# Attention weighing with the high and low probability halves in one matmul, and a paired-tile pool carved out of the half-slot pool

A Trainium2 kernel in Tile, reviewed for correctness before it was run.

## The reference

~~~python
import jax, jax.numpy as jnp
from jax import lax
import numpy as np
D_MODEL = 1024
BATCH = 1
SEQ = 1024
DEPTH = 2
A_HEADS = 4
A_KEY_DIM = 128
A_VAL_DIM = 128
A_KEY_WIDTH = A_HEADS * A_KEY_DIM
A_WIDTH = A_HEADS * A_VAL_DIM
HGRN_CHUNK = 64
B_WIDTH = D_MODEL - A_WIDTH
B_BLOCKS = 8
B_BLOCK_DIM = B_WIDTH // B_BLOCKS
B_CONV = 4
RG_C = 8.0
C_HEADS = 16
C_HEAD_DIM = D_MODEL // C_HEADS
Q_BLOCK = 128
D_FF = 2816
FFN_CONV = 3
EPS = 1e-6
N_EVEN = (DEPTH + 1) // 2
N_ODD = DEPTH // 2
EVEN_SIZES = (A_KEY_WIDTH, A_KEY_WIDTH, A_WIDTH, A_WIDTH, B_WIDTH, B_WIDTH)
EVEN_IN = sum(EVEN_SIZES)
ODD_SIZES = (D_MODEL, D_MODEL, D_MODEL, C_HEADS)
ODD_IN = sum(ODD_SIZES)
kernel_name = 'hybrid_hgrn2_rglru_fox_convffn'
def rms_norm(x, gain):
    xf = x.astype(jnp.float32)
    y = xf * lax.rsqrt(jnp.mean(xf * xf, axis=-1, keepdims=True) + EPS)
    return (y * gain.astype(jnp.float32)).astype(x.dtype)
def split_cols(t, sizes):
    return jnp.split(t, list(np.cumsum(sizes)[:-1]), axis=-1)
def causal_dwconv(x, w, b):
    K, C = w.shape
    y = lax.conv_general_dilated(x, w[:, None, :].astype(x.dtype), window_strides=(1,),
                                 padding=[(K - 1, 0)], dimension_numbers=('NWC', 'WIO', 'NWC'),
                                 feature_group_count=C)
    return y + b.astype(x.dtype)
def hgrn2_mix(q, f_logit, v, g, lb, norm_gain):
    Bsz, T, _ = q.shape
    N = T // HGRN_CHUNK
    def heads(t, d):
        return t.reshape(Bsz, N, HGRN_CHUNK, A_HEADS, d).transpose(0, 3, 1, 2, 4)
    forget = lb + (1.0 - lb) * jax.nn.sigmoid(f_logit.astype(jnp.float32))
    qh = heads(jax.nn.silu(q.astype(jnp.float32)), A_KEY_DIM)
    kh = heads(1.0 - forget, A_KEY_DIM)
    bcum = jnp.cumsum(heads(jnp.log(forget), A_KEY_DIM), axis=3)
    vh = heads(v.astype(jnp.float32), A_VAL_DIM)
    b_last = bcum[:, :, :, -1:]
    q_dec = qh * jnp.exp(bcum)
    scores = jnp.einsum('bhnck,bhnsk->bhncs', q_dec, kh * jnp.exp(-bcum))
    causal = jnp.tril(jnp.ones((HGRN_CHUNK, HGRN_CHUNK), dtype=bool))
    scores = jnp.where(causal, scores, 0.0)
    o_intra = jnp.einsum('bhncs,bhnsv->bhncv', scores, vh)
    chunk_upd = jnp.einsum('bhnck,bhncv->bhnkv', kh * jnp.exp(b_last - bcum), vh)
    chunk_dec = jnp.exp(b_last[:, :, :, 0])
    def step(S, inp):
        dec, upd = inp
        return dec[..., None] * S + upd, S
    S0 = jnp.zeros((Bsz, A_HEADS, A_KEY_DIM, A_VAL_DIM), jnp.float32)
    _, S_prev = lax.scan(step, S0, (jnp.moveaxis(chunk_dec, 2, 0), jnp.moveaxis(chunk_upd, 2, 0)))
    S_prev = jnp.moveaxis(S_prev, 0, 2)
    o = o_intra + jnp.einsum('bhnck,bhnkv->bhncv', q_dec, S_prev)
    o = o.transpose(0, 2, 3, 1, 4).reshape(Bsz, T, A_HEADS, A_VAL_DIM)
    o = o * lax.rsqrt(jnp.mean(o * o, axis=-1, keepdims=True) + EPS)
    o = o * norm_gain.astype(jnp.float32).reshape(A_HEADS, A_VAL_DIM)
    return o.reshape(Bsz, T, A_WIDTH) * jax.nn.sigmoid(g.astype(jnp.float32))
def block_diag(x, w, b):
    xb = x.reshape(x.shape[0], x.shape[1], B_BLOCKS, B_BLOCK_DIM)
    return jnp.einsum('btni,nij->btnj', xb, w.astype(jnp.float32)).reshape(x.shape) + b.astype(jnp.float32)
def rglru_mix(x_br, y_br, conv_w, conv_b, wa, ba, wx, bx, lam):
    xf = causal_dwconv(x_br, conv_w, conv_b).astype(jnp.float32)
    r = jax.nn.sigmoid(block_diag(xf, wa, ba))
    i = jax.nn.sigmoid(block_diag(xf, wx, bx))
    log_a = -RG_C * r * jax.nn.softplus(-lam.astype(jnp.float32))
    a = jnp.exp(log_a)
    u = jnp.sqrt(-jnp.expm1(2.0 * log_a)) * (i * xf)
    def combine(left, right):
        a1, b1 = left
        a2, b2 = right
        return a1 * a2, a2 * b1 + b2
    _, h = lax.associative_scan(combine, (a, u), axis=1)
    return h * jax.nn.gelu(y_br.astype(jnp.float32))
def fox_attention(q, k, v, f_logit):
    Bsz, T, _ = q.shape
    def heads(t):
        return t.astype(jnp.float32).reshape(Bsz, T, C_HEADS, C_HEAD_DIM).transpose(0, 2, 1, 3)
    qh = heads(q) * (C_HEAD_DIM ** -0.5)
    kh, vh = heads(k), heads(v)
    c = jnp.cumsum(jax.nn.log_sigmoid(f_logit.astype(jnp.float32)), axis=1).transpose(0, 2, 1)
    outs = []
    for blk in range(T // Q_BLOCK):
        s0 = blk * Q_BLOCK
        end = s0 + Q_BLOCK
        logits = jnp.einsum('bhqd,bhkd->bhqk', qh[:, :, s0:end], kh[:, :, :end])
        logits = logits + c[:, :, s0:end, None] - c[:, :, None, :end]
        mask = (s0 + jnp.arange(Q_BLOCK))[:, None] >= jnp.arange(end)[None, :]
        p = jax.nn.softmax(jnp.where(mask, logits, -jnp.inf), axis=-1)
        outs.append(jnp.einsum('bhqk,bhkd->bhqd', p, vh[:, :, :end]))
    o = jnp.concatenate(outs, axis=2)
    return o.transpose(0, 2, 1, 3).reshape(Bsz, T, D_MODEL)
def conv_ffn(x, w_up, conv_w, conv_b, w_down):
    hid = causal_dwconv(x @ w_up, conv_w, conv_b)
    gate, val = jnp.split(hid, 2, axis=-1)
    return (jax.nn.gelu(gate) * val) @ w_down
def setup_inputs(seed: int = 0) -> dict:
    key = jax.random.key(seed)
    ks = jax.random.split(key, 20)
    f32 = jnp.float32
    nrm = jax.random.normal
    a0 = jax.random.uniform(ks[11], (N_EVEN, B_WIDTH), f32, 0.9 ** (1.0 / RG_C), 0.999 ** (1.0 / RG_C))
    return {
        'x': nrm(ks[0], (BATCH, SEQ, D_MODEL), f32),
        'norm_gains': 1.0 + 0.1 * nrm(ks[1], (DEPTH, 4, D_MODEL), f32),
        'even_w_in': nrm(ks[2], (N_EVEN, D_MODEL, EVEN_IN), f32) * D_MODEL ** -0.5,
        'hgrn_lb_logits': 0.1 * nrm(ks[3], (DEPTH + 1, A_KEY_WIDTH), f32),
        'hgrn_norm': 1.0 + 0.1 * nrm(ks[4], (N_EVEN, A_WIDTH), f32),
        'rg_conv_w': nrm(ks[5], (N_EVEN, B_CONV, B_WIDTH), f32) * B_CONV ** -0.5,
        'rg_conv_b': 0.01 * nrm(ks[6], (N_EVEN, B_WIDTH), f32),
        'rg_wa': nrm(ks[7], (N_EVEN, B_BLOCKS, B_BLOCK_DIM, B_BLOCK_DIM), f32) * B_BLOCK_DIM ** -0.5,
        'rg_ba': 0.01 * nrm(ks[8], (N_EVEN, B_WIDTH), f32),
        'rg_wx': nrm(ks[9], (N_EVEN, B_BLOCKS, B_BLOCK_DIM, B_BLOCK_DIM), f32) * B_BLOCK_DIM ** -0.5,
        'rg_bx': 0.01 * nrm(ks[10], (N_EVEN, B_WIDTH), f32),
        'rg_lambda': jnp.log(a0) - jnp.log1p(-a0),
        'even_w_out': nrm(ks[12], (N_EVEN, A_WIDTH + B_WIDTH, D_MODEL), f32) * (A_WIDTH + B_WIDTH) ** -0.5,
        'odd_w_in': nrm(ks[13], (N_ODD, D_MODEL, ODD_IN), f32) * D_MODEL ** -0.5,
        'fox_f_bias': jax.random.uniform(ks[14], (N_ODD, C_HEADS), f32, 1.0, 5.0),
        'odd_w_out': nrm(ks[15], (N_ODD, D_MODEL, D_MODEL), f32) * D_MODEL ** -0.5,
        'ffn_w_up': nrm(ks[16], (DEPTH, D_MODEL, 2 * D_FF), f32) * D_MODEL ** -0.5,
        'ffn_conv_w': nrm(ks[17], (DEPTH, FFN_CONV, 2 * D_FF), f32) * FFN_CONV ** -0.5,
        'ffn_conv_b': 0.01 * nrm(ks[18], (DEPTH, 2 * D_FF), f32),
        'ffn_w_down': nrm(ks[19], (DEPTH, D_FF, D_MODEL), f32) * D_FF ** -0.5,
    }
def reference(x, norm_gains, even_w_in, hgrn_lb_logits, hgrn_norm, rg_conv_w, rg_conv_b, rg_wa, rg_ba,
              rg_wx, rg_bx, rg_lambda, even_w_out, odd_w_in, fox_f_bias, odd_w_out,
              ffn_w_up, ffn_conv_w, ffn_conv_b, ffn_w_down):
    lb_all = jnp.cumsum(jax.nn.softmax(hgrn_lb_logits.astype(jnp.float32), axis=0), axis=0)
    for l in range(DEPTH):
        g = norm_gains[l]
        h = rms_norm(x, g[0])
        if l % 2 == 0:
            e = l // 2
            qa, fa, ia, ga, xb, yb = split_cols(h @ even_w_in[e], EVEN_SIZES)
            oa = hgrn2_mix(qa, fa, ia, ga, lb_all[l], hgrn_norm[e])
            ob = rglru_mix(xb, yb, rg_conv_w[e], rg_conv_b[e], rg_wa[e], rg_ba[e], rg_wx[e], rg_bx[e], rg_lambda[e])
            mix = jnp.concatenate([oa, ob], axis=-1).astype(h.dtype) @ even_w_out[e]
        else:
            o = l // 2
            qc, kc, vc, fc = split_cols(h @ odd_w_in[o], ODD_SIZES)
            mix = fox_attention(qc, kc, vc, fc + fox_f_bias[o]).astype(h.dtype) @ odd_w_out[o]
        x = x + rms_norm(mix, g[1])
        h = rms_norm(x, g[2])
        x = x + rms_norm(conv_ffn(h, ffn_w_up[l], ffn_conv_w[l], ffn_conv_b[l], ffn_w_down[l]), g[3])
    return x
_drawn_inputs = setup_inputs
def setup_inputs(seed=0):
    import zlib
    import numpy as np
    out = dict(_drawn_inputs(seed))
    spreads = {}
    factors = {'hgrn_lb_logits': 8.0, 'rg_ba': 34.946, 'rg_bx': 25.755, 'ffn_conv_b': 4.76}
    for name, (base, spread) in spreads.items():
        noise = np.random.default_rng([zlib.crc32(name.encode()), seed]).standard_normal(out[name].shape)
        drawn = base * np.exp(spread * noise) if base else spread * noise
        out[name] = __import__('jax').numpy.asarray(drawn.astype(out[name].dtype))
    for name, factor in factors.items():
        out[name] = (out[name] * factor).astype(out[name].dtype)
    return out
~~~

## The kernel before

This version passed the check below.

Parts that the change does not touch are left out, as marked.

~~~python
from contextlib import ExitStack
import concourse.bass as bass
import concourse.tile as tile
from concourse import mybir
from concourse.masks import make_identity
from concourse._compat import with_exitstack
F32 = mybir.dt.float32
F32R = mybir.dt.float32r
I32 = mybir.dt.int32
BF16 = mybir.dt.bfloat16
U8 = mybir.dt.uint8
AF = mybir.ActivationFunctionType
ALU = mybir.AluOpType
AX = mybir.AxisListType
PSUM = bass.MemoryType.PSUM
DRAM = bass.MemoryType.DRAM
P = 128
D = 1024
T = 1024
KT = D // P
HT = 512
NH = T // HT
DFF = 2816
FT = DFF // P
EPS = 1e-6
NEG = -3.0e38
NSLOT = 23
NHALF = 11
KEY_STEPS, SCORE_STEPS, GATE_STEPS, MIX_STEPS, OUT_STEPS = 26, 8, 14, 20, 20
NORM_STEPS, DOWN_NORM_STEPS, TURN_STEPS = ((36, 46), (36, 30)), (36, 56), 2
AHEAD = 6
HF = FT // 2
PASSES = ((0, 1), (2, 3)), ((0, 1), (2,), (3,))
# ... lines 34 to 51 left out
    w_up: bass.AP,
    w_down: bass.AP,
    out: bass.AP,
):
    nc = tc.nc
    act, dve, pe, pool = nc.scalar, nc.vector, nc.tensor, nc.gpsimd
    const = ctx.enter_context(tc.tile_pool(name="const", bufs=1))
    dram = ctx.enter_context(tc.tile_pool(name="dram", bufs=1, space=DRAM))
    small = ctx.enter_context(tc.tile_pool(name="small", bufs=3))
    psp = ctx.enter_context(tc.tile_pool(name="psp", bufs=2, space=PSUM))
    rawp = ctx.enter_context(tc.tile_pool(name="rawp", bufs=3))
    wp = ctx.enter_context(tc.tile_pool(name="wp", bufs=4))
    hpool = ctx.enter_context(tc.tile_pool(name="hpool", bufs=4))
    low = [False]
    pools = {}
    stage = [None]
    def open_stage(**bufs):
        if stage[0] is not None:
            stage[0].close()
        stage[0] = ExitStack()
        pools.clear()
        for name, n in bufs.items():
            pools[name] = stage[0].enter_context(tc.tile_pool(name=name, bufs=n, reuse_waits="tile"))
    def open_rows():
        open_stage(s4=NSLOT, s2=NHALF)
    open_rows()
    def slot(name, shape=(P, D), dt=F32):
        return pools["s4"].tile(list(shape), dt, tag="s4", name=name)
    def half_slot(name, shape=(P, HT), dt=F32):
        return pools["s2"].tile(list(shape), dt, tag="s2", name=name)
    def bank(name):
        return psp.tile([P, HT], F32, tag="b4", name=name, bufs=4)
    def pj():
        return psp.tile([P, HT], F32, tag="pj", name="pj")
    def tr():
        return psp.tile([P, 4, P], F32, tag="tr", name="tr")
    x_rows = [x[0, t * P : (t + 1) * P, :] for t in range(8)]
    out_rows = [out[0, t * P : (t + 1) * P, :] for t in range(8)]
    mids = [
        [dram.tile([P, D], F32, tag=f"mid{i}_{t}", name=f"mid{i}_{t}") for t in range(8)]
        for i in range(3)
    ]
    hidden = [
        {
            nm: [dram.tile([P, n, HT] if n > 1 else [P, HT], F32, tag=f"{nm}_{l}_{f}", name=f"{nm}_{l}_{f}") for f in range(HF)]
            for nm, n in (("a11", 1), ("a2", 2), ("s21", 2), ("s3", 1), ("s4", 1))
        }
        for l in range(2)
    ]
    started = [dram.tile([P, 2, HT], F32, tag=f"started{f}", name=f"started{f}") for f in range(AHEAD)]
    ident = const.tile([P, P], F32, name="ident")
    make_identity(nc, ident)
    later = []
    def after(n, fn):
        later.append([n, fn])
    def run_later(force=False):
        for it in later:
            it[0] -= 1
        while later:
            due = [it for it in later if force or it[0] <= 0]
            if not due:
                break
            for it in due:
                later.remove(it)
                it[1]()
    def rsqrt(v, n, tagp):
        y = small.tile([P, n], F32, tag=f"ry{n}", name=f"ry_{tagp}")
        c = small.tile([P, n], F32, tag=f"rc{n}", name=f"rc_{tagp}")
# ... lines 120 to 137 left out
    def load_split(src, a, alloc=None):
        b = HT // a
        raw = rawp.tile([P, a, b], F32, tag="raw", name="raw")
        nc.sync.dma_start(out=raw, in_=src)
        if alloc is None:
            hl = wp.tile([P, 2, a, b], F32R, tag="hl", name="hl")
# ... lines 144 to 147 left out
        return hl
    def split(hi, lo, src):
        act.copy(hi, src)
        dve.tensor_tensor(out=lo, in0=src, in1=hi.bitcast(F32), op=ALU.subtract)
    def mm3(o, wh, wl, xh, xl, start, stop, taps=False):
        pe.matmul(o, wh, xh, start=start, stop=False, skip_group_check=taps)
        pe.matmul(o, wh, xl, start=False, stop=False, skip_group_check=taps)
        pe.matmul(o, wl, xh, start=False, stop=stop, skip_group_check=taps)
    def load_cols(w, alloc=None):
        return [load_split(w[i].rearrange("p (k c) -> p k c", k=4), 4, alloc) for i in range(2)]
# ... lines 158 to 166 left out
    def new_half(i):
        return tuple(hpool.tile([P, KT, HT], F32R, tag="hT", name=f"h{s}{i}") for s in "hl")
    def new_h():
        return [new_half(i) for i in range(NH)]
    def rows_cols():
        return [hpool.tile([P, KT, HT], F32, tag="hT", name=f"hb{i}") for i in range(NH)]
    def gain_bcast(l, i):
        gs = []
        for n in range(2):
            g = half_slot(f"gain{l}{i}")
            nc.gpsimd.dma_start(out=g, in_=gains[l, i, n * HT : (n + 1) * HT].partition_broadcast(P))
            gs.append(g)
        return gs
    def root(a, b):
        nv, y, c = (small.tile([P, 1], F32, tag=f"r{t}", name=f"r{t}") for t in "vyc")
# ... lines 182 to 191 left out
    def moments(n, parts):
        if n == 1:
            return root(*parts)
        ss = small.tile([P, n], F32, tag=f"m{n}", name="ss")
# ... lines 196 to 202 left out
    def norm_rows(xts, g, spare=None):
        n = len(xts)
        ss = small.tile([P, n], F32, tag=f"ss{n}", name="ss")
# ... lines 206 to 219 left out
    def turns(ts, hts, h, new=None):
        new = new or tr
        def turn(t, ht, q):
            c0 = (t % 4) * P
            tp = new()
            for k in range(4):
                pe.transpose(tp[:, k, :], ht[:, (4 * q + k) * P : (4 * q + k + 1) * P], ident)
            if not isinstance(h[t // 4], tuple):
                act.copy(h[t // 4][:, 4 * q : 4 * q + 4, c0 : c0 + P], tp)
                return
            hh, hl = h[t // 4]
            split(hh[:, 4 * q : 4 * q + 4, c0 : c0 + P], hl[:, 4 * q : 4 * q + 4, c0 : c0 + P], tp)
        return [lambda t=t, ht=ht, q=q: turn(t, ht, q) for t, ht in zip(ts, hts) for q in range(2)]
    def turn_later(ts, hts, h, n, new=None, gap=TURN_STEPS):
        for i, fn in enumerate(turns(ts, hts, h, new)):
            after(n + gap * i, fn)
    def pre_norm(ts, xts, g, h):
        hts = norm_rows(xts, g)
        turn_later(ts, hts, h, NORM_STEPS[ts[0] // 4][ts[0] // 2 % 2], gap=1 if ts[0] == 6 else TURN_STEPS)
    def tok_proj(half, tiles, wsrc, xsrc, gpost, dst, tail, early, passes=((0, 1, 2, 3),), beside=None, part=None, kept={}, primed=None):
        nk = len(tiles)
        ss0 = small.tile([P, 4], F32, tag="ss0", name="ss0")
        ss1 = small.tile([P, 4], F32, tag="ss1", name="ss1")
        def product(nh, acc, ks):
            for k in ks:
                w = kept[k] if nh and k in kept else load_split(wsrc(k, nh), 1)
                if beside and nh == 0:
                    beside(k)
                at = tiles[k]
                for tt, o in acc.items():
                    ah = at[:, 0, tt * P : (tt + 1) * P]
                    al = at[:, 1, tt * P : (tt + 1) * P]
                    mm3(o, ah, al, w[:, 0, 0], w[:, 1, 0], k == ks[0], k == ks[-1])
                    run_later()
        acc = {tt: bank("dn") for tt in range(4)}
        product(0, acc, range(nk))
        y0, y1 = {}, {}
        for tt in range(4):
            y0[tt] = half_slot("y0")
            act.activation(out=y0[tt], in_=acc[tt], func=AF.Square, accum_out=ss0[:, tt : tt + 1])
            dve.tensor_tensor(out=y0[tt], in0=acc[tt], in1=gpost[0], op=ALU.mult)
        def squares(tts):
            for tt in tts:
                y1[tt] = slot("y1")
                if part:
                    dve.tensor_tensor(out=y1[tt][:, :HT], in0=acc[tt], in1=part[tt], op=ALU.add)
                    acc[tt] = y1[tt][:, :HT]
                junk = half_slot("junk") if len(tts) == 1 else y1[tt][:, HT:]
                act.activation(out=junk, in_=acc[tt], func=AF.Square, accum_out=ss1[:, tt : tt + 1])
        def gains(tts):
            for tt in tts:
                dve.tensor_tensor(out=y1[tt][:, HT:], in0=acc[tt], in1=gpost[1], op=ALU.mult)
        def load_res(tt):
            xt = slot("xt")
            nc.sync.dma_start(out=xt, in_=xsrc[4 * half + tt])
            return xt
        res, rest = {}, []
        for ps in passes:
            if part:
                acc = dict(enumerate([pj(), pj()] + [tr().rearrange("p a b -> p (a b)") for _ in range(2)]))
                product(1, acc, [nk - 1])
            else:
                acc = {tt: bank("dn") for tt in ps}
                product(1, acc, sorted(range(nk), key=lambda k: (k + 0.5 if k < len(kept) else (k - len(kept) + 0.7) * nk / (nk - len(kept)))))
            if early:
                squares(ps)
                if primed and ps == passes[-1]:
                    primed()
                if primed:
                    res = {tt: load_res(tt) for tt in ps}
                gains(ps)
            for n in range(0, len(ps), 2):
                tts = ps[n : n + 2]
                xts, spare = [], []
                last = len(tts) == 1
                if not early:
                    squares(tts)
                if last:
                    gains(tts)
                cols = slice(tts[0], tts[-1] + 1)
                rs = moments(len(tts), [ss0[:, cols], ss1[:, cols]])
                if not early and not last:
                    gains(tts)
                for i, tt in enumerate(tts):
                    xt = res.pop(tt) if tt in res else load_res(tt)
                    y, r = y1[tt], rs[:, i : i + 1]
                    for cs, src in ((slice(0, HT), y0[tt]), (slice(HT, D), y[:, HT:])):
                        dve.scalar_tensor_tensor(
                            out=y[:, cs], in0=src, scalar=r, in1=xt[:, cs], op0=ALU.mult, op1=ALU.add
# ... lines 309 to 322 left out
    def combined(raws, begun, busy=pool):
        a11, a12, a21, a22 = raws
        def split_of(src, eng):
            w = wp.tile([P, 2, 4, P], F32R, tag="hl", name="hl")
# ... lines 327 to 329 left out
        def mixed(eng, a, b, op):
            t = pools["ws"].tile([P, 4, P], F32, tag="ws", name="ws")
# ... lines 332 to 334 left out
        if begun:
            s2 = mixed(dve, s1, a11, ALU.subtract)
            yield split_of(s2, dve)
            yield split_of(s1, dve)
            yield split_of(mixed(busy, a11, a21, ALU.subtract), dve)
            yield split_of(mixed(dve, a12, s2, ALU.subtract), dve)
            yield split_of(a22, dve)
            return
        yield split_of(a11, pool)
        yield split_of(s1, dve)
        s2 = mixed(dve, s1, a11, ALU.subtract)
        yield split_of(s2, dve)
        yield split_of(mixed(dve, a12, s2, ALU.subtract), dve)
        yield split_of(mixed(pool, a11, a21, ALU.subtract), dve)
        yield split_of(a12, pool)
        yield split_of(a22, dve)
    def up(l, hb, load_first, begin_down):
        cw = cws[l]
        def operand(own):
            shape = [P, 2, 4, HT]
            if own:
                return pools["ops"].tile(shape, F32R, tag="ops", name="op")
            return hpool.tile(shape, F32R, tag="hT", name="op")
# ... lines 358 to 360 left out
        def raw(f, s, i, own=None):
            own = "uraw" in pools and (s == 0 or own)
            name = "uraw" if own else "raw"
            t = (pools["uraw"] if own else rawp).tile([P, 4, P], F32, tag=name, name=name)
            nc.sync.dma_start(out=t, in_=w_up[l, s * FT + f, i].rearrange("p (k c) -> p k c", k=4))
            return t
        def tap(name="tap"):
            return pools["tap"].tile([P, HT], F32, tag="tap", name=name)
        def room(name):
            tag = "cc" if name == "c" else "cy"
            return pools[tag].tile([P, T], F32, tag=tag, name=name)
        def product(o, a, b, start):
            for k in range(4):
                mm3(o, a[:, 0, k], a[:, 1, k], b[:, 0, k], b[:, 1, k], start and k == 0, k == 3, True)
                run_later()
        def conv(s, f, c):
# ... lines 377 to 391 left out
        for n in range(0, AHEAD, 2):
            ws = [[], []]
            for i in range(2):
                for e, f in enumerate(order[n : n + 2]):
                    a = raw(f, 0, i)
                    w = wp.tile([P, 2, 4, P], F32R, tag="hl", name="hl")
# ... lines 398 to 401 left out
            for e in range(2):
                y, x, p1 = pj(), bank("x"), half_slot("p1")
                product(y, ws[e][0], b11, True)
                act.copy(x, y)
# ... lines 406 to 408 left out
            for e in range(2):
                c1 = half_slot("c1")
                product(xs[e], ws[e][1], b21, False)
                act.copy(c1, xs[e])
                nc.sync.dma_start(out=started[n + e][:, 1], in_=c1)
        run_later(True)
        open_stage(ops=4, uraw=5, ws=4, tap=4, cc=3, cy=3)
        def factors(n):
            f = order[n]
# ... lines 418 to 422 left out
        room2 = pools["ops"].tile([P, 2, 4, HT], F32, tag="ops", name="m")
# ... lines 424 to 431 left out
        def rest():
            for b, src in ((t1, h11), (t3, h12), (b22, h22), (t4, h21)):
                for n in range(2):
                    if b is t3:
                        dve.tensor_tensor(out=h12[n], in0=h22[n], in1=h12[n], op=ALU.subtract)
                    split_k(b, 2 * n, src[n])
                yield
        others = rest()
        def sums(n, g0, gt, c):
# ... lines 441 to 451 left out
            dve.tensor_tensor(out=s, in0=gt[:, first[0]], in1=g0[:, first[0]], op=ALU.subtract)
            nc.sync.dma_start(out=d["s4"][f], in_=s)
        def begin(n):
            p1, c1 = tap("p1"), room("c")
# ... lines 456 to 459 left out
        for n in range(2):
            p1, c1 = begin(n)
            y = pj()
            act.copy(y, p1)
            begun.append([y, bank("z"), tap("u2"), tap("q"), c1])
        for (y, _, u2, _, _), w in zip(begun, lead):
            product(y, w, t2, False)
# ... lines 467 to 475 left out
        for n, f in enumerate(order):
# ... lines 477 to 492 left out
            else:
                y, z, u2, q = pj(), bank("z"), tap("u2"), tap("q")
            def second():
                o = y
# ... lines 497 to 523 left out
            else:
                c1, x, w3 = room("c"), bank("x"), None
                product(y, next(take), b11, True)
                act.copy(x, y)
# ... lines 528 to 547 left out
            act.copy(c2[:, first[0]], y)
            if n == 0 or n + 1 >= AHEAD:
                ahead()
            vl = conv(1, f, c2)
            dve.tensor_tensor(out=gt, in0=gt, in1=vl, op=ALU.mult)
            sums(n, g0, gt, c1)
            g0, ws, early = gt, more, nxt
        open_rows()
    def down(l, xsrc, dst, tail, primed):
        d = hidden[l]
        lo, hi = slice(0, HT), slice(HT, D)
        last = l == 1
        passes = PASSES[last]
        held, tens, kept, t2 = [None] * 4, {}, {}, {}
        made, st = [], {}
        def hold(b):
            held[b] = [hpool.tile([P, 8, HT], F32, tag="hT", name="wd"), None]
        def rest_of(b):
            held[b][1] = slot("we", (P, 2, HT))
            if b // 2 not in tens:
                tens[b // 2] = slot("wf", (P, 2, HT))
        def block(b, k):
# ... lines 570 to 579 left out
        def make_t2(k):
            t2[k] = half_slot("t2")
            less(t2[k], b22(k), b11(k))
        def make_t4(k):
            dve.tensor_tensor(out=b21(k), in0=b21(k), in1=b11(k), op=ALU.add)
        products = [
            (lambda k: d["a11"][k], b11, None),
            (lambda k: d["a2"][k][:, 0], b21, lambda k: less(b11(k), b12(k), b11(k))),
            (lambda k: d["s21"][k][:, 0], lambda k: t2[k], make_t2),
            (lambda k: d["s21"][k][:, 1], b11, lambda k: less(b21(k), b21(k), b22(k))),
            (lambda k: d["s4"][k], b22, lambda k: less(b12(k), b22(k), b12(k))),
            (lambda k: d["s3"][k], b12, make_t4),
        ]
        steps = [(n, k, range(4)) for n in range(6) for k in range(HF)]
        steps += [(6 + p, k, tts) for p, tts in enumerate(passes) for k in range(HF)]
        raws = {}
        def fetch(i):
            n, k, tts = steps[i]
            cs = slice(tts[0] * P, (tts[-1] + 1) * P)
            src = products[n][0](k) if n < 6 else d["a2"][k][:, 1, cs]
            if i < 4:
                r = pools["uraw"].tile([P, 4, P], F32, tag="uraw", name="ar").rearrange("p a b -> p (a b)")
            elif i % 2 or i < 8:
                r = rawp.tile([P, HT], F32, tag="raw", name="ar")
            else:
                r = half_slot("ar")
            r = r[:, : cs.stop - cs.start]
            nc.sync.dma_start(out=r, in_=src)
            raws[i] = r
        def keep(k):
            if k < 4 or last:
                if k % 4 == 0:
                    st["keep"] = hpool.tile([P, 4, 2, HT], F32R, tag="hT", name="kept")
                return st["keep"][:, k % 4]
            return slot("kept", (P, 2, HT), F32R) if k < 8 else None
        def make():
            i = len(made)
            if i == len(steps):
                return
            n, k, tts = steps[i]
            if i >= 4:
                for _ in range(2):
                    if rows:
                        b, kk = rows.pop(0)
                        if held[b] is None:
                            hold(b)
                        if kk >= 8 and held[b][1] is None:
                            rest_of(b)
                        load_row(b, kk)
                while st["fetched"] < min(i + 6, len(steps)):
                    fetch(st["fetched"])
                    st["fetched"] += 1
            if n < 6 and products[n][2]:
                products[n][2](k)
            r = raws.pop(i)
            a = st["ring"][:, i % 4] if i < 8 else st["al"][i % 4]
            w_ = r.shape[-1]
            split(a[:, 0, :w_], a[:, 1, :w_], r)
            if n > 6 and k in kept:
                w = kept[k]
            else:
                w = keep(k) if n == 6 else None
                if w is not None:
                    kept[k] = w
                else:
                    w = wp.tile([P, 2, HT], F32R, tag="hl", name="hl")
                src = products[n][1](k) if n < 6 else b21(k)
                split(w[:, 0], w[:, 1], src)
            made.append((a, w))
        def early():
            st["ring"] = hpool.tile([P, 4, 2, HT], F32R, tag="hT", name="ring")
# ... lines 651 to 663 left out
        def run():
# ... lines 665 to 667 left out
            sums = [[small.tile([P, 4], F32, tag=f"sq{h}{n}", name=f"sq{h}{n}", bufs=1) for n in range(2)] for h in range(2)]
            done = [0]
            def product(accs, start):
                n, _, tts = steps[done[0]]
                for k in range(HF):
# ... lines 673 to 676 left out
                    for j, i in enumerate(tts):
                        cs = slice(j * P, (j + 1) * P)
                        mm3(accs[i], a[:, 0, cs], a[:, 1, cs], w[:, 0], w[:, 1], start and k == 0, k == HF - 1, True)
                        run_later()
            def square(h, n, i, src):
                act.activation(out=half_slot("junk"), in_=src, func=AF.Square, accum_out=sums[h][n][:, i : i + 1])
            def add(i, cs, o):
                dve.tensor_tensor(out=ys[i][:, cs], in0=o, in1=ys[i][:, cs], op=ALU.add)
            ya = [pj(), pj()] + [tr().rearrange("p a b -> p (a b)") for _ in range(2)]
            product(ya, True)
            for i in range(4):
                act.copy(ys[i][:, lo], ya[i])
            x = [bank("x") for _ in range(4)]
            product(x, True)
            for i in range(4):
# ... lines 692 to 694 left out
            for i in range(4):
                act.copy(ys[i][:, hi], ya[i])
            z = [bank("z") for _ in range(4)]
            product(z, True)
            for i in range(4):
# ... lines 700 to 729 left out
            for ps in passes:
                product(ya, False)
                for i in ps:
                    act.copy(ys[4 + i][:, lo], ya[i])
                    square(1, 0, i, ya[i])
                if primed and ps == passes[-1]:
                    primed()
                rest.append(finish(1, ps))
# ... lines 738 to 745 left out
    fgc = const.tile([P, 3, 4], F32, name="fgc")
    hvec = const.tile([P, 16], F32, name="hvec")
    vec = const.tile([P, 48], F32, name="vec")
    gcol = const.tile([P, KT], F32, name="gcol")
    sph = const.tile([P, 4], F32, name="sph")
    spn = const.tile([P, 4], F32, name="spn")
    cws = [const.tile([P, 4, 2 * FT], F32, name=f"cw{l}") for l in range(2)]
    ones = const.tile([P, P], F32, name="ones")
    fb = const.tile([16, 1], F32, name="fb")
    rh = const.tile([P, 4, 3], F32, name="rh")
    mask = const.tile([P, 4, P], U8, name="mask")
    cmask = const.tile([P, P], U8, name="cmask")
    negs = const.tile([P, P], F32, name="negs")
# ... lines 759 to 761 left out
    def mixer_vectors():
        lbv = vec[:, 0:12].rearrange("p (r h) -> p r h", r=3)
        mx = small.tile([P, 4], F32, tag="mx", name="mx", bufs=1)
        dve.tensor_tensor(out=mx, in0=lbv[:, 0], in1=lbv[:, 1], op=ALU.max)
        dve.tensor_tensor(out=mx, in0=mx, in1=lbv[:, 2], op=ALU.max)
        ex = small.tile([P, 3, 4], F32, tag="ex", name="ex", bufs=1)
# ... lines 768 to 778 left out
    def decay_vectors():
        lam = vec[:, 44:48]
        e = small.tile([P, 4], F32, tag="se", name="se", bufs=1)
        a1 = small.tile([P, 4], F32, tag="sa", name="sa", bufs=1)
        a2 = small.tile([P, 4], F32, tag="sb", name="sb", bufs=1)
# ... lines 784 to 811 left out
    def hgrn_blocks(hd):
# ... lines 813 to 890 left out
        def combine(half, states):
# ... lines 892 to 906 left out
            ss = small.tile([P, 4], F32, tag="ss4", name="ss4")
# ... lines 908 to 927 left out
    def rg_x(c):
        cc = slice(c, c + 1)
        bdw = const.tile([P, 2, P], F32, tag="bdw", name="bdw")
# ... lines 931 to 1002 left out
    def root_squares(half, acc):
# ... lines 1004 to 1006 left out
        ss = small.tile([P, 4], F32, tag="rx", name="rx")
# ... lines 1008 to 1073 left out
    od = [[dram.tile([P, HT], F32, tag=f"od{j}_{i}", name=f"od{j}_{i}") for i in range(NH)] for j in range(8)]
    qa = dram.tile([16, 4, T], F32, tag="qa", name="qa")
    ka = dram.tile([16, 4, T], F32, tag="ka", name="ka")
    zd = dram.tile([16, T], F32, tag="zd", name="zd")
    gs = {}
    def gate_setup():
# ... lines 1080 to 1085 left out
        wr = rawp.tile([P, KT, 16], F32, tag="raw", name="wfr")
# ... lines 1087 to 1103 left out
    def gate_logits(half):
# ... lines 1105 to 1107 left out
        for k in range(KT):
            pe.matmul(o, wf[:, k, :], hh[:, k, :], start=(k == 0), stop=False)
            pe.matmul(o, wf[:, k, :], hl[:, k, :], start=False, stop=(k == KT - 1))
        zt = half_slot("zt", (16, HT))
        act.copy(zt, o[32:48, :])
        dve.scalar_tensor_tensor(out=zt, in0=o[0:16, :], scalar=fb, in1=zt, op0=ALU.add, op1=ALU.add)
        nc.sync.dma_start(out=zd[:, half * HT : (half + 1) * HT], in_=zt)
    def gate_sums():
        z, e, s1, s2, ls = gs["seg"][:5]
        nc.sync.dma_start(out=z, in_=zd.rearrange("h (s c) -> (h s) c", c=P))
        dve.scalar_tensor_tensor(out=e, in0=z, scalar=-1.0, in1=z, op0=ALU.mult, op1=ALU.min)
        act.activation(out=e, in_=e, func=AF.Exp)
        log1p_into(ls, e, s1, s2)
        dve.tensor_scalar(out=z, in0=z, scalar1=0.0, scalar2=None, op0=ALU.min)
        dve.scalar_tensor_tensor(out=ls, in0=ls, scalar=-2.0, in1=z, op0=ALU.mult, op1=ALU.add)
        dve.tensor_tensor_scan(s1, ones, ls, 0.0, ALU.mult, ALU.add)
    def gate_rows():
        s1, pfx, c, crs = gs["seg"][2], gs["seg"][6], gs["seg"][7], gs["crs"]
        off = pj()
        pe.matmul(off[:, 0:2], pfx, s1[:, P - 2 : P], start=True, stop=True)
        offs = small.tile([P, 1], F32, tag="offs", name="offs", bufs=1)
        dve.tensor_copy(offs, off[:, 1:2])
        for n, (sign, dst, r0) in enumerate(((1.0, qa, 2), (-1.0, ka, 0))):
            dve.tensor_scalar(out=c, in0=s1, scalar1=offs, scalar2=sign, op0=ALU.add, op1=ALU.mult)
            split(crs[:, 2 * n], crs[:, 2 * n + 1], c)
            for i in range(2):
                nc.sync.dma_start(
# ... lines 1135 to 1144 left out
    def qkv_slots(par, nm):
        if (par, nm) not in bufs:
            if nm == "v":
                bufs[par, nm] = [slot("v", (P, 8, P), F32R) for _ in range(2)]
# ... lines 1149 to 1151 left out
    MINE = [slice(0, 64), slice(64, 128)]
    def evac_q(j, half, o):
        cs = slice(half * HT, (half + 1) * HT)
        q1, q2 = proj[j]["q"]
        for i in range(2):
            mine, oth = MINE[i], MINE[1 - i]
            act.mul(q1[i][mine, cs], o[mine, :], 0.125)
            nc.sync.dma_start(out=q1[i][oth, cs].bitcast(F32), in_=q1[i][mine, cs].bitcast(F32))
            dve.scalar_tensor_tensor(
                out=q2[i][0:64, cs], in0=o[mine, :], scalar=0.125,
                in1=q1[i][mine, cs].bitcast(F32), op0=ALU.mult, op1=ALU.subtract,
            )
    def evac_k(j, half, o):
        cs = slice(half * HT, (half + 1) * HT)
        k1, k2 = proj[j]["k"]
        for i in range(2):
            mine, oth = MINE[i], MINE[1 - i]
            act.copy(k1[i][mine, cs], o[mine, :])
            nc.sync.dma_start(out=k2[i][0:64, cs].bitcast(F32), in_=k1[i][mine, cs].bitcast(F32))
            dve.tensor_tensor(
                out=k1[i][oth, cs], in0=o[mine, :], in1=k1[i][mine, cs].bitcast(F32), op=ALU.subtract
            )
    def evac_v(j, half, o):
        vT = half_slot("vT")
        act.copy(vT, o)
        vs = proj[j]["v"]
        def finish():
            t = tr() if j == 7 else pj().rearrange("p (a b) -> p a b", b=P)
            for i in range(4):
                pe.transpose(t[:, i, :], vT[:, i * P : (i + 1) * P], ident)
            kb = slice(4 * half, 4 * half + 4)
            for i in range(2):
                mine, oth = MINE[i], MINE[1 - i]
                split(vs[i][:, kb, mine], vs[i][:, kb, oth], t[:, :, mine])
            if half:
                proj[j]["ready"] = True
        after(4, finish)
    EVAC = {"q": evac_q, "k": evac_k, "v": evac_v}
    COL = {"q": 0, "k": 8, "v": 16}
    def project(j, order):
        pr = proj[j] = {"ready": False, "scores": False}
        ws = {}
        def fetch(nm):
            alloc = None
            if j == 0 and nm == "v":
                alloc = lambda shape: slot("w0", shape, F32R)
            ws[nm] = load_cols(w_qkv[COL[nm] + j], alloc)
# ... lines 1199 to 1203 left out
        for nm, half in order:
            if nm not in ws:
                fetch(nm)
            o = bank("pr") if j == 0 and nm == "q" else pj()
            for _ in proj_steps(o, ws[nm], h3, half):
                run_later()
                yield
            EVAC[nm](j, half, o)
            if nm == "k" and half:
                pr["scores"] = True
                if j:
# ... lines 1215 to 1219 left out
    GORD = [(0, 0), (1, 3), (0, 1), (1, 2), (1, 1), (0, 2), (1, 0), (0, 3)]
    GLAST = [(0, 0), (1, 1), (1, 0), (0, 1), (1, 3), (0, 2), (1, 2), (0, 3)]
    LOOK, LOOKLAST = 3, 6
    def attention():
        groups = [(j, i, g4) for j in range(8) for i, g4 in (GORD if j < 7 else GLAST)]
        units, pieces = [], []
        for gi, (j, i, g4) in enumerate(groups):
            first = len(units)
            units += [(gi, u) for u in range(g4 + 1)]
            for b in (2 * g4, 2 * g4 + 1):
                for c0 in range(0, (b + 1) * P, HT):
                    pieces.append([first - (LOOK if j < 7 else LOOKLAST), gi, b, c0])
        nxt, cnt = 10**9, 0
        for pc in reversed(pieces):
            st_ = min(pc[0], nxt)
            if st_ == nxt and cnt == 2:
                st_ -= 1
            cnt = cnt + 1 if st_ == nxt else 1
            nxt = pc[0] = st_
        prs = [{} for _ in groups]
        outs = {}
        pend = []
        def score(gi, b, c0):
            j, i, g4 = groups[gi]
            q1, q2 = (proj[j]["q"][n][i] for n in range(2))
            k1, k2 = (proj[j]["k"][n][i] for n in range(2))
            nk = (b + 1) * P
            qs = slice(b * P, nk)
            st = prs[gi].setdefault(b, {"lgs": []})
            if c0 == 0:
                st["nm"] = small.tile([P, 2], F32, tag="nm", name="nm", bufs=6)
                st["sm"] = small.tile([P, 2], F32, tag="sm", name="sm", bufs=6)
                st["p"] = slot("pl") if b >= 4 else half_slot("ps")
            nm, sm, p = st["nm"], st["sm"], st["p"]
            n = min(HT, nk - c0)
            cs = slice(c0, c0 + n)
            lg = bank("lg")
            pe.matmul(lg[:, :n], q1[:, qs], k1[:, cs], start=True, stop=False)
            pe.matmul(lg[:, :n], q2[0:68, qs], k2[0:68, cs], start=False, stop=True)
            if c0 + n == nk:
                dve.copy_predicated(lg[:, n - P : n], cmask, negs)
# ... lines 1261 to 1266 left out
            if c0 + n < nk:
                return
            if len(lgs) == 2:
                dve.tensor_tensor(out=nm[:, 0:1], in0=nm[:, 0:1], in1=nm[:, 1:2], op=ALU.min)
            for x0, (lg, n, cs) in enumerate(lgs):
                act.activation(
                    out=p[:, cs], in_=lg[:, :n], func=AF.Exp, bias=nm[:, 0:1], accum_out=sm[:, x0 : x0 + 1]
                )
            if len(lgs) == 2:
                dve.tensor_tensor(out=sm[:, 0:1], in0=sm[:, 0:1], in1=sm[:, 1:2], op=ALU.add)
            dve.reciprocal(out=sm[:, 0:1], in_=sm[:, 0:1])
            dve.tensor_scalar(out=p[:, :nk], in0=p[:, :nk], scalar1=sm[:, 0:1], scalar2=None, op0=ALU.mult)
        def turn_unit(gi, u):
            j, i, g4 = groups[gi]
            pr = [prs[gi][2 * g4 + e2]["p"] for e2 in range(2)]
            last = u == g4
            t = tr().rearrange("p a b -> p (a b)")
            kb = 2 * u
            for e2 in range(2):
                pe.transpose(t[:, e2 * P : e2 * P + P], pr[e2][:, kb * P : kb * P + P], ident)
            n = 256
            for e2 in ((1,) if last else (0, 1)):
                pe.transpose(t[:, n : n + P], pr[e2][:, kb * P + P : kb * P + 2 * P], ident)
                n += P
            pt = [half_slot("pt", (P, HT), F32R) for _ in range(2)]
            split(pt[0][:, :n], pt[1][:, :n], t[:, :n])
            return gi, u, pt, n
        def weigh_unit(gi, u, pt, n):
            j, i, g4 = groups[gi]
            v = proj[j]["v"][i]
            mine, oth = MINE[i], MINE[1 - i]
            last = u == g4
            kb = 2 * u
            if u == 0:
                outs[gi] = bank("o")[:, :256]
            o = outs[gi]
            for s in range(2):
                pe.matmul(
                    o, v[:, kb, :], pt[s][:, 0:256], start=(u == 0 and s == 0), stop=False,
                    skip_group_check=True,
                )
            oc = o[:, 128:256] if last else o
            for s in range(2):
                pe.matmul(
                    oc, v[:, kb + 1, :], pt[s][:, 256:n], start=False, stop=(last and s == 1),
                    skip_group_check=True,
                )
            if last:
                ot = half_slot("ot", (P, 256))
                act.copy(ot[mine, :], o[oth, :])
                dve.tensor_tensor(out=ot[mine, :], in0=o[mine, :], in1=ot[mine, :], op=ALU.add)
                c0 = 256 * (g4 % 2)
                nc.sync.dma_start(out=od[j][g4 // 2][mine, c0 : c0 + 256], in_=ot[mine, :])
        at = 0
        for n in range(len(units) + 1):
            while at < len(pieces) and pieces[at][0] <= n:
                _, gi, b, c0 = pieces[at]
                at += 1
                yield groups[gi][0], "s", n
                score(gi, b, c0)
            if n < len(units):
                yield groups[units[n][0]][0], "t", n
                pend.append(turn_unit(*units[n]))
            if len(pend) == 2 or n == len(units):
                yield groups[pend[0][0]][0], "w", n
                weigh_unit(*pend.pop(0))
    ms = [[None] * 8 for _ in range(NH)]
    part = []
    EARLY = 2
    def load_mix(half, j):
        m = ms[half][j] = slot("m1", (P, 2, HT), F32R)
        oj = rawp.tile([P, HT], F32, tag="raw", name="oj")
        nc.sync.dma_start(out=oj, in_=od[j][half])
        act.copy(m[:, 0], oj)
        pool.tensor_tensor(out=m[:, 1], in0=oj, in1=m[:, 0].bitcast(F32), op=ALU.subtract)
# ... lines 1342 to 1384 left out
    def tail_attention(ts, xts, spare):
        if not g3:
            g3.extend(gain_bcast(1, 0))
        hts = norm_rows(xts, g3, spare)
        if ts[0] < 4:
            turn_later(
                ts, hts, h3, DOWN_NORM_STEPS[ts[0] // 2], lambda: bank("tp").rearrange("p (a b) -> p a b", b=P), 1
            )
            return None
# ... lines 1394 to 1419 left out
    for j, kind, n in attention():
# ... lines 1421 to 1425 left out
        while credit >= 1.0:
            credit -= 1.0
            more()
        if kind == 't' and first_turn:
            first_turn = False
            more(6)
        while j not in proj or not proj[j]["ready" if kind == "w" else "scores"]:
            if not more():
                break
    while more():
# ... lines 1436 to 1451 left out
_INS = [
# ... lines 1453 to 1455 left out
_OUTS = [((1, 1024, 1024), "float32")]
# ... lines 1457 to 1494 left out
def kernel(**inputs):
# ... lines 1496 to 1503 left out
    for name in _INS:
        a = _np.ascontiguousarray(laid[name])
        arrays[f"in_{name}_dram"] = a
        args.append(nc.dram_tensor(f"in_{name}_dram", a.shape, _mybir.dt.from_np(a.dtype), kind="ExternalInput").ap())
    for i, (shape, dtype) in enumerate(_OUTS):
        dt = _mybir.dt.from_np(_np.dtype(dtype))
        args.append(nc.dram_tensor(f"out_{i}_dram", shape, dt, kind="ExternalOutput").ap())
# ... lines 1511 to 1516 left out
~~~

## The change

The change halves the number of matmuls that weigh the values. The high and low parts of the transposed probabilities sit side by side in one `[P, 2, HT]` tile, so one 512-column matmul replaces two of 256 columns, and the two halves of the bank are added at evacuation. To house these tiles in the same SBUF bytes, the row stages split the eleven half slots into five half slots and three pairs. The `y0` and `ar` buffers take halves of pairs through `pair_slot`, so the smaller half-slot pool is left to the remaining users.

~~~diff
--- before.py
+++ after.py
@@ -72,14 +72,22 @@
         pools.clear()
         for name, n in bufs.items():
             pools[name] = stage[0].enter_context(tc.tile_pool(name=name, bufs=n, reuse_waits="tile"))
     def open_rows():
-        open_stage(s4=NSLOT, s2=NHALF)
-    open_rows()
+        open_stage(s4=NSLOT, s2=NHALF - 6, pt=3)
+    open_stage(s4=NSLOT, s2=NHALF)
+    pair = [None, 0]
     def slot(name, shape=(P, D), dt=F32):
         return pools["s4"].tile(list(shape), dt, tag="s4", name=name)
     def half_slot(name, shape=(P, HT), dt=F32):
         return pools["s2"].tile(list(shape), dt, tag="s2", name=name)
+    def pair_slot(name, dt=F32):
+        if "pt" not in pools:
+            return half_slot(name, dt=dt)
+        if pair[0] is not pools["pt"] or pair[1] == 2:
+            pair[:] = pools["pt"], 0, pools["pt"].tile([P, 2, HT], dt, tag="pt", name=name)
+        pair[1] += 1
+        return pair[2][:, pair[1] - 1]
     def bank(name):
         return psp.tile([P, HT], F32, tag="b4", name=name, bufs=4)
     def pj():
         return psp.tile([P, HT], F32, tag="pj", name="pj")
@@ -254,9 +262,9 @@
         acc = {tt: bank("dn") for tt in range(4)}
         product(0, acc, range(nk))
         y0, y1 = {}, {}
         for tt in range(4):
-            y0[tt] = half_slot("y0")
+            y0[tt] = pair_slot("y0")
             act.activation(out=y0[tt], in_=acc[tt], func=AF.Square, accum_out=ss0[:, tt : tt + 1])
             dve.tensor_tensor(out=y0[tt], in0=acc[tt], in1=gpost[0], op=ALU.mult)
         def squares(tts):
             for tt in tts:
@@ -601,9 +609,9 @@
                 r = pools["uraw"].tile([P, 4, P], F32, tag="uraw", name="ar").rearrange("p a b -> p (a b)")
             elif i % 2 or i < 8:
                 r = rawp.tile([P, HT], F32, tag="raw", name="ar")
             else:
-                r = half_slot("ar")
+                r = pair_slot("ar")
             r = r[:, : cs.stop - cs.start]
             nc.sync.dma_start(out=r, in_=src)
             raws[i] = r
         def keep(k):
@@ -1287,35 +1295,28 @@
             n = 256
             for e2 in ((1,) if last else (0, 1)):
                 pe.transpose(t[:, n : n + P], pr[e2][:, kb * P + P : kb * P + 2 * P], ident)
                 n += P
-            pt = [half_slot("pt", (P, HT), F32R) for _ in range(2)]
-            split(pt[0][:, :n], pt[1][:, :n], t[:, :n])
+            pt = pools["pt"].tile([P, 2, HT], F32R, tag="pt", name="pt")
+            split(pt[:, 0, :n], pt[:, 1, :n], t[:, :n])
             return gi, u, pt, n
         def weigh_unit(gi, u, pt, n):
             j, i, g4 = groups[gi]
             v = proj[j]["v"][i]
             mine, oth = MINE[i], MINE[1 - i]
             last = u == g4
             kb = 2 * u
             if u == 0:
-                outs[gi] = bank("o")[:, :256]
+                outs[gi] = bank("o").rearrange("p (s c) -> p s c", s=2)
             o = outs[gi]
-            for s in range(2):
-                pe.matmul(
-                    o, v[:, kb, :], pt[s][:, 0:256], start=(u == 0 and s == 0), stop=False,
-                    skip_group_check=True,
-                )
-            oc = o[:, 128:256] if last else o
-            for s in range(2):
-                pe.matmul(
-                    oc, v[:, kb + 1, :], pt[s][:, 256:n], start=False, stop=(last and s == 1),
-                    skip_group_check=True,
-                )
+            pe.matmul(o, v[:, kb, :], pt[:, :, 0:256], start=(u == 0), stop=False, skip_group_check=True)
+            oc = o[:, :, 128:256] if last else o
+            pe.matmul(oc, v[:, kb + 1, :], pt[:, :, 256:n], start=False, stop=last, skip_group_check=True)
             if last:
                 ot = half_slot("ot", (P, 256))
-                act.copy(ot[mine, :], o[oth, :])
-                dve.tensor_tensor(out=ot[mine, :], in0=o[mine, :], in1=ot[mine, :], op=ALU.add)
+                act.copy(ot[mine, :], o[oth, 0])
+                for s in range(2):
+                    dve.tensor_tensor(out=ot[mine, :], in0=o[mine, s], in1=ot[mine, :], op=ALU.add)
                 c0 = 256 * (g4 % 2)
                 nc.sync.dma_start(out=od[j][g4 // 2][mine, c0 : c0 + 256], in_=ot[mine, :])
         at = 0
         for n in range(len(units) + 1):
~~~

## The check

The check is the build for the chip, then a run in the instruction-level simulator with its race detector on. The run must end, and the outputs must be finite and agree with the reference within bounds. The ways it can end:

A. it passes
B. a data race: two accesses to the same memory (SBUF, PSUM or DRAM) that nothing orders, a PSUM bank conflict among them
C. a semaphore race: a wait that different increments can meet, or an increment or clear that is not ordered with a wait and can change what the wait sees
D. deadlock or hang: instructions wait on each other for ever, whether the build finds the cycle, the simulator stops, or the run times out
E. NaN or inf turns up in an output or on the way
F. wrong values: finite, but they differ from the reference by more than the check allows
G. a read of memory that was never written or still holds another tile's data, or an access out of bounds
H. the build refuses the kernel: no space, an operand or instruction that the hardware rules do not allow, or a check of the builder such as low-precision accumulation
I. the chip stops the program with an error

## The review, before the run

**Arithmetic, safe.** `v` holds high values in `mine` columns and low values in `oth`. Bank half 0 is the product with the high probabilities, half 1 with the low. Evacuation adds `o[oth, 0]`, `o[mine, 0]` and `o[mine, 1]`. Only low×low is dropped, which is negligible.

**Matmul shapes, safe.** `pt[:, :, 0:256]` is 2×256 = 512 columns, one bank. On the last unit n = 384, so `pt[:, :, 256:n]` is 2×128 and matches `o[:, :, 128:256]`. The unwritten tail of `pt` is not read.

**PSUM bits, safe.** `start=(u == 0)` now writes all 512 columns, so every later accumulation lands on set bits. This matches the Trainium skill's PSUM page on clearing a whole bank.

**Space, safe.** 5×2 KiB + 3×4 KiB = 22 KiB, equal to 11×2 KiB.

**`pair_slot`, safe.**
- The identity test on `pools["pt"]` restarts the pair at each stage.
- `ar` takes even i from 8: 40 calls for layer 0 and 46 for layer 1. `y0` takes 4 per call. All are even, so no half-used pair survives into attention.
- Six fetches ahead hold three even steps, at most two pairs of three.
- Steps below 8 never reach it inside `up`'s stage.

**`pt` in attention, safe.** `pend` holds at most two units, and there are three tiles.

**Half slots outside attention.** `tok_proj` needs two `gpost` and two next gains, which is four of five. `down` in layer 0 with `junk` is the tight one: two `gpost`, two next gains and one `junk`, five of five. The omitted lines could add one more.

**Half slots in attention, least trusted.** Blocks with b < 4 take `half_slot("ps")`, live from their exp until the group's last `turn_unit`.
- Under `GORD` the peak is four (the next group is scored at step 11 before turn 11), plus one `vT`. Five is enough.
- `GLAST` puts the four small groups first with `LOOKLAST = 6`. Head 7 starts at unit 140. The two-per-step pass scores (0,0) at 134, (1,1) at 135, (1,0) at 137 and (0,1) at 138.
- Their last turns are 140, 142, 143 and 145. Eight `ps` tiles are therefore live before turn 140, against five slots.
- The old pool held eight `ps`, one pending `pt` pair and one `vT`: exactly eleven.

Waiting alone is not fatal. Turn 140 reads only granted tiles, and its `pt` slot comes from an earlier weigh. It frees two slots for the sixth and seventh `ps`, and turn 142 would free the eighth.

The cycle comes from head 7's values. `evac_v` takes `vT` from the half slots, and `finish` uses `t = tr() if j == 7`, the tag that `turn_unit` uses. Tiles of one tag are first written in code order.
- If a `vT` is emitted after the sixth `ps` at 137, it queues behind that tile.
- Its `tr` then blocks the later turns' `tr`. The sixth `ps` waits for turn 140, turn 140 waits behind `finish`'s `tr`, and `finish` waits for `vT`.
- A `vT` emitted just before the weigh at 141 closes the same loop through the eighth `ps` and turn 142.

The weigh of unit 140 demands `proj[7]["ready"]` at step 141, so `vT` cannot come after turn 142. Only both value halves emitted before step 137 escape. Keys are demanded at 134. Head 5's values, in the same parity buffer, are in use until 120. A pace spread over head 6's 20 units puts the value halves at about 137 to 140. The credit lines and the projection order are omitted, so this is likely but not certain.

**Races and NaN.** The tile framework orders both halves of a pair, and the hand-off through `od` is unchanged.

Chances: A 0.31, B 0.02, C 0.01, D 0.56, E 0.01, F 0.03, G 0.02, H 0.03, I 0.01.

Forecast: D.

## The result

The version deadlocked.

~~~text
DeadlockException: Deadlock detected!
Tile ps_14614 (needed by I-14620, InstActivation from kernel.py::1280) is waiting for a slot of tag 's2' of pool 's2' (bufs=5); all of that tag's slots are held by ps_14443, ps_14454, ps_14492, ps_14503, ps_14590.
Tile lg_14713 (needed by I-14714, InstMatmult from kernel.py::1265) is waiting for a slot of tag 'b4' of pool 'psp' (bufs=4); all of that tag's slots are held by lg_14615, lg_14662, lg_14676, o_14643.
Tile raw_14918 (needed by I-14919, InstDMACopy from kernel.py::149) is waiting for a slot of tag 'raw' (without tag= or offset=, a tile's tag is its name) of pool 'rawp' (bufs=3); all of that tag's slots are held by raw_14796, raw_14838, raw_14874.
Tile hl_14798 (needed by I-14799, InstTensorCopy from kernel.py::154) is waiting for a slot of tag 'hl' (without tag= or offset=, a tile's tag is its name) of pool 'wp' (bufs=4); all of that tag's slots are held by hl_14653, hl_14691, hl_14724, hl_14755.
If the tiles on a line above must be live at the same time, raise bufs= for their tag or give some of them another tag.
  line 1512, in kernel: with _tile.TileContext(nc) as tc:
~~~

## The repair

A later version passed the same check. Against the failing version:

~~~diff
--- before.py
+++ after.py
@@ -67,19 +67,19 @@
     stage = [None]
     def open_stage(**bufs):
         if stage[0] is not None:
             stage[0].close()
         stage[0] = ExitStack()
         pools.clear()
         for name, n in bufs.items():
             pools[name] = stage[0].enter_context(tc.tile_pool(name=name, bufs=n, reuse_waits="tile"))
     def open_rows():
-        open_stage(s4=NSLOT, s2=NHALF - 6, pt=3)
+        open_stage(s4=NSLOT, s2=NHALF - 4, pt=2)
     open_stage(s4=NSLOT, s2=NHALF)
     pair = [None, 0]
     def slot(name, shape=(P, D), dt=F32):
         return pools["s4"].tile(list(shape), dt, tag="s4", name=name)
     def half_slot(name, shape=(P, HT), dt=F32):
         return pools["s2"].tile(list(shape), dt, tag="s2", name=name)
     def pair_slot(name, dt=F32):
         if "pt" not in pools:
             return half_slot(name, dt=dt)
@@ -1251,19 +1251,22 @@
             j, i, g4 = groups[gi]
             q1, q2 = (proj[j]["q"][n][i] for n in range(2))
             k1, k2 = (proj[j]["k"][n][i] for n in range(2))
             nk = (b + 1) * P
             qs = slice(b * P, nk)
             st = prs[gi].setdefault(b, {"lgs": []})
             if c0 == 0:
                 st["nm"] = small.tile([P, 2], F32, tag="nm", name="nm", bufs=6)
                 st["sm"] = small.tile([P, 2], F32, tag="sm", name="sm", bufs=6)
-                st["p"] = slot("pl") if b >= 4 else half_slot("ps")
+                if b == 1:
+                    st["p"] = prs[gi][0]["room"][:, P : 3 * P]
+                else:
+                    st["room"] = st["p"] = slot("pl") if b >= 4 else half_slot("ps")
             nm, sm, p = st["nm"], st["sm"], st["p"]
             n = min(HT, nk - c0)
             cs = slice(c0, c0 + n)
             lg = bank("lg")
             pe.matmul(lg[:, :n], q1[:, qs], k1[:, cs], start=True, stop=False)
             pe.matmul(lg[:, :n], q2[0:68, qs], k2[0:68, cs], start=False, stop=True)
             if c0 + n == nk:
                 dve.copy_predicated(lg[:, n - P : n], cmask, negs)
             x0 = c0 // HT
~~~

## Which parts matter

Each of these was run through the same check:

- only the part of the repair at lines 76 to 76 (from `open_stage(s4=NSLOT, s2=NHALF - 6, pt=3)`) of the failing version: deadlocked, as before
- only the part of the repair at lines 1260 to 1260 (from `st["p"] = slot("pl") if b >= 4 else half_slot("ps")`) of the failing version: deadlocked, as before

## Why

**The count.** `open_stage(s4=NSLOT, s2=NHALF - 6, pt=3)` leaves five half slots for rows. In `score`, `st["p"] = slot("pl") if b >= 4 else half_slot("ps")` takes one per small block, held until that group's last `turn_unit`.

Each head has 20 units, so head 7 starts at unit 140. `GLAST` puts four small groups first. With `LOOKLAST = 6` and two pieces per step, their scores fall at:
- step 134: (0,0)
- step 135: (1,1)
- step 137: (1,0)
- step 138: (0,1)

Their last turns are 140, 142, 143 and 145. Eight `ps` tiles are thus asked for before turn 140, against five slots.

**Matching the message.** The held tiles read as pair, pair, one: `ps_14443`/`ps_14454`, `ps_14492`/`ps_14503` and `ps_14590`. The waiter `ps_14614` is then the sixth, the second block of (1,0) at step 137.

In code order the sequence is:
1. `ps_14614` with its bank `lg_14615`, and the Exp I-14620.
2. `o_14643` at the end of step 137. Unit 136 opens head 6's last group there, and its bank is held until unit 139 is weighed at step 140.
3. `lg_14662` and `lg_14676` at step 138, for the seventh and eighth `ps`.
4. `lg_14713` at step 139, the first piece of (1,3).
5. Turn 140, at step 140.

The seventh and eighth `ps` queue behind the sixth. Three `lg` banks therefore wait for Exps that cannot be written, and `o` holds the fourth. These are exactly the four holders listed for `b4`. `lg_14713` waits for them, while the `ps` slots wait for turn 140, whose transposes come later in the code than I-14714. That closes the cycle, provided the tensor engine does not run them ahead of I-14714. The `raw` and `hl` lines look like loads backed up behind it; their code is partly left out.

**The repair.** Block 0 uses 128 of a tile's 512 columns. `prs[gi][0]["room"][:, P : 3 * P]` puts block 1's 256 columns in the same tile, so a group with g4 = 0 takes one slot. The demand before turn 140 becomes 1 + 2 + 1 + 2 = 6. The other line sets `s2=NHALF - 4`, which is seven, and pays with one pair (`pt=2`): 7×2 + 2×4 = 22 KiB, as before.

The part runs fit this count:
- Pool sizes alone leave eight `ps` against seven slots.
- Sharing alone leaves six against five.

Both deadlocked. By the count, one Exp is stuck in each case, that of the second block of (0,1) at step 138. Its `lg`, the `o` bank and the two `lg` of step 139, whose Exps come behind the stuck one, fill the four banks before turn 140. That is counted from the code, since those messages are not printed. Together, six fit in seven, so the repair cures the shortage. The `"room"` key in the `else` branch only carries the tile to block 1.

**Not settled.** No line names a `tr` or `pt` tile, so no slot shortage is shown for the turns themselves. What kept turn 140 from running ahead of I-14714 is not printed. The simplest reading is that the tensor engine keeps the written order here, so that I-14714, which lacks a slot, holds up turn 140's transposes. Six slots with sharing is not run.

## On a chip

The build stopped with a `DeadlockException`, so no program reached a chip. The Trainium skill's "Debugging Trainium Hangs" lists an unsatisfiable set of waits as a cause of hangs, so a program issued with these waits would be expected to hang rather than give wrong numbers; no run shows this.

## The review in hindsight

The letter was right, and so was the arithmetic that decided it: "Eight `ps` tiles are therefore live before turn 140, against five slots."

The closing of the cycle is not the one the message shows. "Waiting alone is not fatal. Turn 140 reads only granted tiles, and its `pt` slot comes from an earlier weigh" checked `pt` but not the banks. A blocked Exp keeps its `lg`, and `psp.tile([P, HT], F32, tag="b4", name=name, bufs=4)` has four slots shared with `o`. Counting the sixth, seventh and eighth `lg` plus the open `o` fills them at step 138. The next score at step 139 stands before turn 140. All of that is in the printed code.

Having dismissed this, the review built the cycle on `vT` and `tr() if j == 7`. The message names no `vT` or `tr` tile, so that route is not what the tool reported. It also made the outcome hang on left-out pacing lines, which lowered the chance given to D.

The count of half slots in attention also left out `ot = half_slot("ot", (P, 256))`.

## What to carry to other kernels

When a pool is split or shrunk, recount the peak demand of every remaining user at the deepest look-ahead, not in the steady pattern: here only the last head's order asked for eight. When a tile must wait for a slot, list what its unissued writer still holds in other pools, since held PSUM banks can block the very work that would free the slot. If two changes repair a shortage together, check each alone against the count; here eight against seven and six against five both still deadlocked.
